# A change to a kernel

A Trainium2 kernel in raw Bass. Each change is traced through the code before it is run; then its result is given, and at the end why.

## The inputs

From the reference program:

~~~python
D_MODEL = 1024
BATCH = 1
SEQ = 512
DEPTH = 1
CONV_DIM = D_MODEL
CONV_KERNEL = 31
SSM_EXPAND = 2
SSM_DIM = SSM_EXPAND * D_MODEL
SSM_HEAD_DIM = 64
SSM_HEADS = SSM_DIM // SSM_HEAD_DIM
SSM_GROUPS = 4
SSM_STATE = 128
SSM_CONV = 4
SSM_CHUNK = 128
SSM_BC = 2 * SSM_GROUPS * SSM_STATE
FFN_DIM = 2816
FFN_CONV = 3
DN_ALPHA = (2 * DEPTH) ** 0.25
DN_BETA = (8 * DEPTH) ** -0.25
LN_EPS = 1e-5
RMS_EPS = 1e-5
IN_SIZES = (2 * CONV_DIM, SSM_DIM, SSM_DIM + SSM_BC, SSM_HEADS, D_MODEL, D_MODEL)
IN_DIM = sum(IN_SIZES)
DEPTH_2 = 2
N_META = 16
MIX_WIDTH = D_MODEL
ATTN_WIDTH = MIX_WIDTH // 2
CONV_WIDTH = MIX_WIDTH - ATTN_WIDTH
HEAD_DIM = 64
N_Q_HEADS = ATTN_WIDTH // HEAD_DIM
N_KV_HEADS = 2
GROUP = N_Q_HEADS // N_KV_HEADS
KV_WIDTH = N_KV_HEADS * HEAD_DIM
CONV_GROUPS = 8
CONV_K = 3
WINDOW = 128
BLOCK = 128
LEAD_PAD = BLOCK - N_META
ROPE_THETA = 500000.0
ROT_DIM = HEAD_DIM // 4
D_FF = 4 * D_MODEL
IN_WIDTH = ATTN_WIDTH + 2 * KV_WIDTH + 3 * CONV_WIDTH
def setup_inputs(seed=0):
    out = dict(first_inputs(seed))
    for name, value in second_inputs(seed + 1).items():
        if name != "x":
            out[name + "_2"] = value
    return out
def setup_inputs(seed=0):
    import zlib
    import numpy as np
    out = dict(_drawn_inputs(seed))
    spreads = {}
    factors = {'conv_dw_b': 4.177,
     'conv_ln_g': 3.74,
     'conv_ln_b': 7.72,
     'ssm_conv_b': 6.191,
     'ssm_d': 6.994,
     'ssm_norm_w': 3.715,
     'ffn_dw_b': 6.411,
     'sinks_2': 8.0}
    for name, (base, spread) in spreads.items():
        noise = np.random.default_rng([zlib.crc32(name.encode()), seed]).standard_normal(out[name].shape)
        drawn = base * np.exp(spread * noise) if base else spread * noise
        out[name] = __import__('jax').numpy.asarray(drawn.astype(out[name].dtype))
    for name, factor in factors.items():
        out[name] = (out[name] * factor).astype(out[name].dtype)
    return out
~~~

## The kernel

This version passes the check below. Parts that the changes do not touch are left out, as marked.

~~~python
import math
from contextlib import ExitStack
import numpy as np
import concourse.bass as bass
from concourse import mybir
F32 = mybir.dt.float32
F32R = mybir.dt.float32r
ALU = mybir.AluOpType
ACT = mybir.ActivationFunctionType
AX_X = mybir.AxisListType.X
P = 128
D = 1024
KD = D // P
T = 512
# ... lines 15 to 18 left out
GH = HEADS // GROUPS
GP = GH // 2
XBC = SSM + 2 * GROUPS * STATE
XT, BT0, CT0, XBCT = SSM // P, SSM // P, SSM // P + GROUPS, XBC // P
TAPS = 31
TAPS_AT = [0, 4, 4, 9, 10, 14, 15, 19, 20, 20]
# ... lines 25 to 35 stand in the diff
LAYERS = 2
X_PARTS = 4
DT_AT = 6
META = 16
L = T + META
# ... lines 41 to 54 left out
        self.name, self.u0, self.z0, self.n, self.nm, self.nk = name, u0, first_tiles, n, nm, nk
# ... lines 56 to 74 left out
WORK, _ = make_plan(True)
# ... lines 76 to 86 left out
    at = 0
# ... lines 88 to 102 left out
def build(nc, xT, metaT, wstream, cols_d, heads_d, const1_d, const2_d, acs_d, outT):
    ctx = ExitStack()
    with ctx:
        sems = {}
        def sem(name):
            sems[name] = ctx.enter_context(nc.semaphore(name))
            return sems[name]
# ... lines 110 to 120 left out
        ahi = fixed("ahi", KD * L, F32R)
        alo = fixed("alo", KD * L, F32R)
        mu, std, rstd = (nc.alloc_sbuf_tensor_at(name, [P, L], F32, offset=top[0] + 4 * L * j)
# ... lines 124 to 126 left out
        def at(name, off, n, dt=F32, parts=P):
            assert R + off + 4 * n <= R_END, (name, R + off + 4 * n - R_END)
            return nc.alloc_sbuf_tensor_at(name, [parts, n], dt, offset=R + off)
        TB = 4 * T
# ... lines 131 to 150 left out
        VW = T + TAPS - 1
        v0 = ssd0 + 23 * TB
        vpad = at("vpad", v0, KD * VW)
        vo0 = v0 + 4 * KD * VW + (-4 * KD * VW) % 64
        vout = at("vout", vo0, KD * T)
        t0 = ssd0 + 16 * TB
        sumsq = [std, rstd, at("sumsq2", t0, T), at("sumsq3", t0 + TB, T)]
        rst = at("rst", t0, T)
# ... lines 159 to 165 stand in the diff
        sig = [mu, std]
        cbm = at("cbm", vo0 + 8 * TB, T)
        m_slot += [at(f"m_slot{s}", vo0 + (2 * s - 2) * TB, T) for s in (2, 3)]
# ... lines 169 to 173 left out
        mixlo = at("mixlo", v0, KD * T, F32R)
        res1 = at("res1", vo0, KD * T)
# ... lines 176 to 178 left out
        res2 = at("res2", (2 * FT + 4) * TB, KD * T)
# ... lines 180 to 216 left out
        PS = ctx.enter_context(nc.psum_tensor("PS", [P, 8 * 512], F32))
        def bank(b, n=512, off=0, parts=P):
            return PS[0:parts, b * 512 + off:b * 512 + off + n]
# ... lines 220 to 255 left out
        def col(name, k):
            a = COLS[name][0]
            if isinstance(k, int):
                return cols[:, a + k:a + k + 1]
            return cols[:, bass.ds(k + a, 1)]
        def cut(t, start, n):
            return t[:, start:start + n] if isinstance(start, int) else t[:, bass.ds(start, n)]
# ... lines 263 to 275 left out
        def norm_sems(name, what="pe act dve hi lo"):
            return {a: sem(f"{name}_{a}") for a in what.split()}
        def after(eng, counter, value):
            eng.wait_ge(counter.sem, value + counter.base)
        n_in, n_conv, n_1, n_2 = ({a: Counter(s) for a, s in norm_sems(name).items()}
# ... lines 281 to 289 left out
        sig_ok, v_ok = sem("sig_ok"), sem("glu_used")
        zs_ok, yg_ok, ysq_ok, ysq_sum = sem("zs_ok"), sem("yg_ok"), sem("ysq_ok"), sem("ysq_sum")
# ... lines 292 to 299 stand in the diff
                                                                      "ffn_hi", "ffn_lo"))
        STEPS = 2 * NB
# ... lines 302 to 307 left out
        norms = {"pre": dict(sq=KD, acc=KD, pe=1, std=1, hi=KD, lo=KD), "attn": dict(hi=4, lo=4),
                 "conv": dict(sq=4, acc=4, pe=1, std=1, dve=4, hi=4, lo=4),
                 "post": dict(sq=KD + 4, acc=KD + 4, pe=2, std=2, dve=2 * KD),
                 "mpre": dict(sq=KD, acc=KD, pe=1, std=1, hi=2 * KD, lo=2 * KD),
                 "mpost": dict(sq=KD + 2, acc=KD + 2, pe=2, std=2, dve=2 * KD)}
        layer_sems = {a: sem(a) for a in per_layer}
        norm_sem = {a: norm_sems(a, " ".join(steps)) for a, steps in norms.items()}
        def layer_counters(l):
# ... lines 316 to 319 left out
            for a, steps in norms.items():
                y["n_" + a] = {e: Counter(s, l * steps[e]) for e, s in norm_sem[a].items()}
# ... lines 322 to 328 stand in the diff
            return k + 1 + (0 if pe_odd else max(k - 1, 0))
        def summed(pe_odd):
            return KD + (0 if pe_odd else KD)
        block = ctx.enter_context(nc.Block())
        def hold(eng, s, value, who):
            if isinstance(s, Counter):
                s, value = s.sem, value + s.base
            if isinstance(value, int):
                assert value >= 0
                if value > 0:
                    eng.wait_ge(s, value)
            else:
                eng.wait_ge(s, value)
                eng.sem_inc(turn[who])
        def units(stage, body, first=0, end=None):
# ... lines 344 to 373 left out
        def _(pool):
            def low(u):
                pool.wait_ge(hi_ready, u + 1)
                pool.wait_ge(lo_ready, u)
                nc.gpsimd.tensor_tensor(wlo[u % 2][:, :], raw[u % 2][:, :], whi[u % 2][:, :].bitcast(F32),
                                        ALU.subtract).then_inc(lo_ready, 1)
            with pool.Fori(0, GROUPS) as g:
                def gated(j):
                    hold(pool, y_ok, g * GP + (j + 1), "pool")
                    hold(pool, zs_ok, 2 * g + (j // 2 + 1), "pool")
                    t = cut(xbc, g * (GP * T) + j * T, T)
# ... lines 385 to 398 stand in the diff
                    after(pool, n["sq"], k + 1)
                    nc.gpsimd.drain()
# ... lines 401 to 406 stand in the diff
            def passes(out, w, blk, hi, lo, first, last):
                wh, wl = (t[:, blk * P:(blk + 1) * P] for t in w)
# ... lines 409 to 411 left out
                for o, h in zip(out, lo):
# ... lines 413 to 435 left out
            def linear(stage, hi, lo, width, parts=1, ready=None, together=0, hooks=None, amid=None,
# ... lines 437 to 439 left out
                def unit(i, s):
# ... lines 441 to 445 left out
                def early(units, ks):
# ... lines 447 to 480 left out
            def spin(turns, b=7):
                for _ in range(turns):
                    nc.tensor.matmul(bank(b, 128, 384), ident, ones, start=True, stop=True)
# ... lines 484 to 486 left out
            def shifted_sums(n, ready, src, sums):
# ... lines 488 to 490 left out
                chunk_sums(src[:, (KD - 1) * T:KD * T], False, True, 7).then_inc(n["pe"].sem, 1)
# ... lines 492 to 524 left out
            def spread(n, pe_odd=True):
                after(pe, n["dve"], summed(pe_odd) + 1)
                for c in range(CHUNKS):
                    row = ident[:, 32 * c:32 * c + 1].to_broadcast([P, P])
# ... lines 529 to 709 left out
            linear(WORK["ssm_out"], yn_hi, yn_lo, T, ready=lambda k: pe.wait_ge(ylo_ok, k + 1), behind=XT // 2)
# ... lines 711 to 720 left out
            for i in range(KD // 2):
                for t in range(2):
                    hold(pe, psum_free[0], (stage.u0 + 1) // 2 + 2 * i + (t - 1), "pe")
                    for s in range(2):
                        slot = stage.slot(s)
                        hold(pe, lo_ready, stage.u0 + 4 * i + (2 * t + s + 1), "pe")
                        for k in range(FT // 2):
# ... lines 728 to 730 left out
                            if (2 * i + t, s, k) == (FIRST, 0, FT // 4):
                                first_mean(n_2, r2_ok, 0)
                            mm = passes([bank(4 + 2 * t)], w2[slot], k, [fhi[:, kk * T:(kk + 1) * T]],
# ... lines 734 to 740 stand in the diff
                    down = WORK[f"down1_{l - 1}"]
                    first_units(stage, [wx[2], w2[stage.slot(1)]], y["n_pre"], every,
                                (2, lambda: sum_half(layers[l - 1]["n_mpost"], 1, KD + 2, down.slot(0) * 4 + 3, every)))
                    unscaled_rest(y["n_pre"], stage, every, 3)
                    after(pe, y["n_pre"]["std"], 1)
                else:
                    unscaled(y["n_pre"], stage, end=3)
# ... lines 748 to 891 left out
        def _(act):
# ... lines 893 to 895 left out
            def split_first(u):
                act.wait_ge(raw_in[u % 2], 16 * (u // 2 + 1))
                nc.scalar.activation(whi[u % 2][:, :], raw[u % 2][:, :], ACT.Copy).then_inc(hi_ready, 1)
            def split_next(stage, i, s):
# ... lines 900 to 905 left out
                nc.scalar.activation(whi[slot][:, :], raw[slot][:, :], ACT.Copy).then_inc(hi_ready, 1)
            def evacuate(stage, body, first=0, end=None):
                def unit(i, s):
                    split_next(stage, i, s)
                    body(i, s, stage.slot(s))
                units(stage, unit, first, end)
            def ln_squares(n, src, beside=None, pe_odd=True):
                for k in range(KD):
# ... lines 914 to 918 left out
                    nc.scalar.activation(sq1[k % 2][:, :], src[:, k * T:(k + 1) * T], ACT.Square).then_inc(n["act"].sem, 1)
# ... lines 920 to 923 left out
            def carried(n, dst, tiles=range(FIRST, KD)):
                for k in tiles:
                    c = slice(k * T, (k + 1) * T)
                    nc.scalar.activation(dst[:, c], alo[:, c].bitcast(F32), ACT.Copy, scale=ALPHA).then_inc(n["hi"].sem, 1)
            def shifted_square(n, src, k):
# ... lines 929 to 931 left out
                nc.scalar.activation(sq1[k % 2][:, :], src[:, k * T:(k + 1) * T], ACT.Square).then_inc(n["act"].sem, 1)
            def shifted_std(n):
                after(act, n["dve"], VAR)
# ... lines 935 to 944 stand in the diff
                    nc.scalar.activation(dst(k), src[:, k * T:(k + 1) * T], func, bias=col(b, k), scale=col(g, k))
                    if hi is not None:
                        drain()
                        nc.scalar.activation(hi[:, k * T:(k + 1) * T], dst(k), ACT.Copy).then_inc(n["hi"].sem, 1)
                    else:
                        drain()
                        fold(layers[0]["n_pre"], "mix_pre_0", k)
            def split_spare(j, u):
                act.wait_ge(raw_in[u % 2], 16 * (u // 2 + 1))
                nc.scalar.activation(wx[j][0][:, :], raw[u % 2][:, :], ACT.Copy).then_inc(hi_ready, 1)
            def split_unit(u, done):
                act.wait_ge(unit_done, done)
                act.wait_ge(raw_in[u % 2], 16 * (u // 2 + 1))
                nc.scalar.activation(whi[u % 2][:, :], raw[u % 2][:, :], ACT.Copy).then_inc(hi_ready, 1)
            def square_half(n, q, h, src, span):
                after(act, n["acc"], q - 1)
                nc.scalar.activation(span.cols(sq3[q % 2], h), src, ACT.Square).then_inc(n["sq"].sem, 1)
            def root_half(n, nk, h, b, span):
                after(act, n["pe"], h + 1)
                nc.scalar.activation(span.cols(std, h), bank(b, span.n // 2), ACT.Sqrt, bias=col("eps6", 0),
                                     scale=1.0 / (nk * P)).then_inc(n["std"].sem, 1)
# ... lines 966 to 969 left out
            def square(n, k, src, span=every):
# ... lines 971 to 973 left out
                nc.scalar.activation(dst if src.shape == dst.shape else split2(dst), src, ACT.Square).then_inc(n["sq"].sem, 1)
            def root(n, nk, b, span=every):
                after(act, n["pe"], 1)
                nc.scalar.activation(span.fit(std[:, 0:span.n]), span.psum(b), ACT.Sqrt, bias=col("eps6", 0),
                                     scale=1.0 / (nk * P)).then_inc(n["std"].sem, 1)
            def fold(n, g, k, span=every):
                t = span.of(hres, k)
                nc.scalar.activation(span.of(ahi, k), t, ACT.Copy, scale=col(g, k)).then_inc(n["hi"].sem, 1)
# ... lines 982 to 994 left out
            def dt_exponential():
# ... lines 996 to 999 left out
                nc.scalar.activation(dtt[2][:, :], dtt[1][:, :], ACT.Exp, scale=-1.0).then_inc(dt_exp, 1)
            stage = WORK["xbc"]
            def xbc_unit(i, s, slot):
                for m in range(2):
                    k = 4 * i + (2 * s + m)
                    nc.scalar.activation(cut(xbc, 2048 * i + (2 * s + m) * T, T), bank(2 * slot + m), ACT.Identity,
                                         bias=col("ssm_b", k), scale=col("ssm_w", 4 * k + 3)).then_inc(conv4_acc, 1)
# ... lines 1007 to 1020 left out
            nc.scalar.activation(tok[:, :], bank(4, 256), ACT.Copy).then_inc(dt_tok, 1)
# ... lines 1022 to 1030 left out
            def x_copy(g, j):
                nc.scalar.activation(x_slot[j % 2][:, :], cut(xbc, g * (GP * T) + j * T, T), ACT.Copy).then_inc(x_ok, 1)
            def group_start(g):
                nc.scalar.activation(b_slot[:, :], cut(xbc, g * T + BT0 * T, T), ACT.Copy).then_inc(b_ok, 1)
# ... lines 1035 to 1045 left out
            for g in range(GROUPS):
# ... lines 1047 to 1066 left out
                def head(q):
# ... lines 1068 to 1075 left out
                    for c in range(CHUNKS):
                        cs = slice(c * CHUNK, (c + 1) * CHUNK)
                        nc.scalar.activation(m_slot[q % 4][:, cs], acs_b[s][:, cs], ACT.Relu,
                                             bias=tok[:, bass.ds(g * GH + (c * 32 + q), 1)], scale=-1.0)
# ... lines 1080 to 1086 left out
                def bt_copy():
                    hold(act, bt_ps, g + 1, "act")
                    hold(act, st_ps, g, "act")
                    nc.scalar.activation(bt_sb[:, 0:384], bank(2, 384), ACT.Copy).then_inc(bt_ok, 1)
# ... lines 1091 to 1129 left out
            def y_high(tiles):
                for k in tiles:
                    act.wait_ge(y_normed, k + 1)
                    nc.scalar.activation(yn_hi[:, k * T:(k + 1) * T], xbc[:, k * T:(k + 1) * T], ACT.Copy
# ... lines 1134 to 1138 left out
            table(ACT.Sqrt)
            act.wait_ge(ss_ps, 1)
            nc.scalar.activation(rst[:, :], bank(4), ACT.Sqrt, bias=col("eps5", 0), scale=1.0 / (GP * P)
# ... lines 1142 to 1176 stand in the diff
            gate(stage, 1, ga)
            ln_squares(n_conv, vout, pe_odd=False)
            gate(stage, 2, ga)
# ... lines 1180 to 1182 left out
            ln_out(n_conv, *conv_out, range(0, 4), False)
            split_next(stage, 1, 1)
            ln_out(n_conv, *conv_out, range(4, KD), False)
            sigmoids(stage, 3, ga)
            def mix_unit(i, s, slot):
                for m in range(2):
                    hold(act, mix_ok, 4 * i + (2 * s + m + 1), "act")
                    c = 2048 * i + (2 * s + m) * T
                    nc.scalar.activation(cut(mixhi, c, T), cut(gb, c, T), ACT.Copy).then_inc(mixhi_ok, 1)
            evacuate(WORK["conv_out"], mix_unit)
            stage_w = WORK["w_o"]
            carried(n_1, res1)
            split_next(stage_w, 0, 0)
            split_next(stage_w, 0, 1)
            table(ACT.Sqrt)
            split_next(stage_w, 1, 0)
            for k in range(KD - 1):
# ... lines 1200 to 1206 stand in the diff
                    k = 2 * i + (s + m * FT)
                    hold(act, flo_ok, 2 * i, "act")
                    nc.scalar.activation(fg[s][m][:, :], bank(2 * slot + m), ACT.Identity, bias=col("ffn_b", k),
                                         scale=col("ffn_w", 3 * k + 2)).then_inc(fa_ok, 1)
# ... lines 1211 to 1213 left out
                nc.scalar.activation(cut(fhi, 2 * T * i + s * T, T), fg[s][1][:, :], ACT.Copy).then_inc(fhi_ok, 1)
            evacuate(stage_u, up_unit)
            stage_d = WORK["ffn_down"]
# ... lines 1217 to 1219 left out
            last = stage_d.n - 1
            for u in range(last):
                split_next(stage_d, u // 2, u % 2)
                if u < KD - FIRST:
                    carried(n_2, res2, [FIRST + u])
                if u % 2 and u // 2 >= FIRST:
                    for k in range(KD)[0 if u // 2 == FIRST else u // 2:u // 2 + 1]:
                        shifted_square(n_2, res2, k)
            split_next(stage_d, last // 2, last % 2)
            shifted_std(n_2)
# ... lines 1230 to 1236 stand in the diff
                stage = WORK[f"in_{l}"]
                near, far = stage.slot(1) * 4, stage.slot(0) * 4
                span, n0 = span_of(l), first_step(l)
                for u in range(3):
                    slot = stage.slot(u % 2)
                    if l and u == 1:
                        for k in range(KD):
                            square(y["n_pre"], k, every.of(hres, k))
# ... lines 1245 to 1275 left out
                def token_rms(b):
# ... lines 1277 to 1280 left out
                    nc.scalar.activation(small[:, 48 + b:49 + b], small[:, 48 + b:49 + b], ACT.Sqrt, bias=col("eps6", 0),
                                         scale=1.0 / 512).then_inc(y["astd_ok"].sem, 1)
                def turned_y(b):
                    after(act, y["yt_ps"], b - n0 // 2 + 1)
                    t0_, skip = max(b * WIN - LEAD, 0), LEAD if b == 0 else 0
                    for j in range(4):
                        o = nc.scalar.activation(ya[:, j * L + t0_:j * L + t0_ + WIN - skip],
                                                 bank(far if b == NB - 1 else far + 3, WIN - skip, j * P + skip), ACT.Copy,
                                                 scale=col(f"attn_g_{l}", j))
# ... lines 1290 to 1333 left out
                def out_half(u, h, m):
# ... lines 1335 to 1340 left out
                    src = bank(split_banks(stage, span, u) + 2 * m + h, span.n // 2)
# ... lines 1342 to 1371 left out
                W = span.n
                for h in range(2):
# ... lines 1374 to 1386 left out
                    def first_relus(s):
                        act.wait_ge(unit_done, stage.u0 + s + 1)
                        for m in range(2):
                            rows = rl[2 * s + m][:, 0:W]
# ... lines 1391 to 1452 left out
        def _(dve):
            drain = nc.vector.drain
            v = nc.vector
            def low(s, n, after_pool=None):
                hold(dve, hi_ready, n + 1, "dve")
                if after_pool is not None:
                    dve.wait_ge(lo_ready, after_pool)
                v.tensor_tensor(wlo[s][:, :], raw[s][:, :], whi[s][:, :].bitcast(F32), ALU.subtract
                                ).then_inc(lo_ready, 1)
            def low_at(u, after_pool=False):
                low(u % 2, u, u if after_pool else None)
            def low_next(stage, i, s):
                low(stage.slot(s), 2 * i + (stage.u0 + s + 2))
            def tap(acc, ps, w, sh, n=T):
                return v.scalar_tensor_tensor(acc[:, sh:n], ps[:, 0:n - sh], w, acc[:, sh:n], ALU.mult, ALU.add)
            def layer_norm(n, src, hi, lo, each=None, pe_odd=True, units=(), late=None, rows=None):
                after(dve, n["pe"], 1)
                for k in range(KD + 1):
                    if k < KD:
                        t = src[:, k * T:(k + 1) * T]
                        v.scalar_tensor_tensor(t, bank(4), -1.0 / D, t, ALU.mult, ALU.add).then_inc(n["dve"].sem, 1)
# ... lines 1474 to 1476 left out
                    elif k > 1 and not pe_odd:
                        after(dve, n["act"], k)
                        drain()
                        v.tensor_tensor(acc1[:, :], acc1[:, :], sq1[(k - 1) % 2][:, :], ALU.add).then_inc(n["dve"].sem, 1)
# ... lines 1481 to 1483 left out
                v.reciprocal(rstd[:, 0:P], std[:, 0:P]).then_inc(n["dve"].sem, 1)
                if rows is None:
                    after(dve, n["pe"], KD + 2 if pe_odd else 3)
                    rows = bank(5)
                else:
                    after(dve, n["act"], KD + 2)
                def act_low(k):
# ... lines 1491 to 1494 left out
                    v.tensor_tensor(lo[:, c], src[:, c], hi[:, c].bitcast(F32), ALU.subtract).then_inc(n["lo"].sem, 1)
                for k in range(KD):
                    t = src[:, k * T:(k + 1) * T]
                    v.tensor_tensor(t, t, rows, ALU.mult).then_inc(n["dve"].sem, 1)
# ... lines 1499 to 1513 left out
            def shifts(n, src, b):
                after(dve, n["pe"], 1)
                drain()
                for k in (FIRST, FIRST + 1, *range(FIRST), *range(FIRST + 2, KD)):
                    o = shift(n, src, k, b)
# ... lines 1519 to 1521 left out
            def square_sum(n, k, sums):
                after(dve, n["act"], k + 1)
                drain()
                v.tensor_tensor(sums[:, :], sq1[0][:, :] if k == 1 else sums[:, :], sq1[k % 2][:, :], ALU.add
                                ).then_inc(square_sums, 1)
            def shifted_sum(src, k, done):
# ... lines 1528 to 1534 stand in the diff
                after(dve, n["pe"], 2)
                v.tensor_scalar(mu[:, 0:P], bank(7, P), 1.0 / D, None, ALU.mult).then_inc(n["dve"].sem, 1)
                drain()
                v.scalar_tensor_tensor(std[:, P:2 * P], mu[:, 0:P], 1.0 / D, bank(7, P), ALU.mult, ALU.mult)
                drain()
                after(dve, n["pe"], 3)
                v.scalar_tensor_tensor(std[:, 2 * P:3 * P], bank(6, P), 1.0 / D, std[:, P:2 * P], ALU.mult, ALU.subtract
# ... lines 1542 to 1558 stand in the diff
                    after(dve, n["hi"], FIRST + k + 1)
                    c = slice(k * T, (k + 1) * T)
                    v.tensor_tensor(lo[:, c], src[:, c], ahi[:, c].bitcast(F32), ALU.subtract).then_inc(n["lo"].sem, 1)
                for k in range(KD):
# ... lines 1563 to 1572 stand in the diff
                        act_low(k - 1)
                if each is None:
                    act_low(KD - 1)
            def add_up(tile, done):
                drain()
                v.tensor_tensor(acc1[:, :], acc1[:, :], tile, ALU.add).then_inc(done, 1)
            def lows(n, k, src, first, span=every):
                after(dve, n["hi"], k + 1)
                v.tensor_tensor(span.of(alo, first + k), src, span.of(ahi, first + k).bitcast(F32), ALU.subtract
                                ).then_inc(n["lo"].sem, 1)
            def add_square(n, k, span=every):
# ... lines 1584 to 1586 left out
                if k == 0:
                    v.tensor_copy(a, q).then_inc(n["acc"].sem, 1)
                else:
                    v.tensor_tensor(a, a, q, ALU.add).then_inc(n["acc"].sem, 1)
# ... lines 1591 to 1594 left out
            def add_square_half(n, q, h, span):
# ... lines 1596 to 1598 left out
                v.tensor_tensor(a, a, span.cols(sq3[q % 2], h), ALU.add).then_inc(n["acc"].sem, 1)
            def residual_half(n, g, span, h, hn, hg, beside):
# ... lines 1601 to 1603 left out
                def low_half(k):
                    if hn is not None:
                        after(dve, hn["hi"], h * KD + k + 1)
                        v.scalar_tensor_tensor(span.half(alo, k, h), span.half(hres, k, h), col(hg, k),
                                               span.half(ahi, k, h).bitcast(F32), ALU.mult, ALU.subtract
                                               ).then_inc(hn["lo"].sem, 1)
                for k in range(KD):
# ... lines 1611 to 1613 left out
                    v.tensor_tensor(r, r, t, ALU.add).then_inc(n["dve"].sem, 1)
# ... lines 1615 to 1619 left out
            def fold(n, g, k, span):
                after(dve, n["hi"], k + 1)
                v.scalar_tensor_tensor(span.of(alo, k), span.of(hres, k), col(g, k), span.of(ahi, k).bitcast(F32),
                                       ALU.mult, ALU.subtract).then_inc(n["lo"].sem, 1)
# ... lines 1624 to 1627 left out
            def residual(n, g, span, each):
                row_scale(n, span)
                for k in range(KD):
# ... lines 1631 to 1633 left out
                    v.tensor_tensor(h, h, t, ALU.add).then_inc(n["dve"].sem, 1)
                    each(k)
            def folding(n, g, span=every):
                def each(k):
                    if k:
                        fold(n, g, k - 1, span)
                    if k == KD - 1:
                        fold(n, g, k, span)
                return each
# ... lines 1643 to 1650 left out
            def long_taps(tiles, a, b, start=None):
                for w in range(a, b) if start is None else [start + k for k in range(a, b)]:
                    drain()
                    for u in tiles:
                        src, acc = cut(vpad, u * VW + w, T), cut(vout, u * T, T)
                        wc = col("conv_w", u * TAPS + w)
                        if isinstance(w, int) and w == 0:
                            v.tensor_scalar(acc, src, wc, col("conv_b", u), ALU.mult, ALU.add)
                        else:
                            v.scalar_tensor_tensor(acc, src, wc, acc, ALU.mult, ALU.add)
# ... lines 1661 to 1700 left out
            def dt_sums():
# ... lines 1702 to 1705 left out
                v.scalar_tensor_tensor(dt_[:, :], q_[:, :], 2.0, x_[:, :], ALU.mult, ALU.add).then_inc(dt_ready, 1)
# ... lines 1707 to 1721 left out
            v.scalar_tensor_tensor(ends[:, 0:128], tok[:, 0:128], -1.0, bank(5, 128), ALU.mult, ALU.add
                                   ).then_inc(end_in, 1)
            units(stage, xbc_unit, DT_AT + 2)
            dve.wait_ge(ends_ok, 1)
# ... lines 1726 to 1732 stand in the diff
                    t = cut(xbc, g * (GP * T) + j * T, T)
                    e = c_slot[j % 2][:, CHUNK:T]
                    v.tensor_tensor(e, bank(2 + j % 2, T - CHUNK, CHUNK), e, ALU.mult)
                    v.scalar_tensor_tensor(t, t, col("ssm_d", g * GP + j), bank(j % 2), ALU.mult, ALU.add)
                    drain()
                    t = cut(xbc, g * (GP * T) + (j * T + CHUNK), T - CHUNK)
                    v.tensor_tensor(t, t, e, ALU.add).then_inc(y_ok, 1)
# ... lines 1740 to 1798 left out
            def gated_sums(tiles):
                for k in tiles:
                    acc = sumsq[k // GP][:, 0:T]
# ... lines 1802 to 1834 left out
            def y_low(k):
# ... lines 1836 to 1839 left out
                v.tensor_tensor(yn_lo[:, c], xbc[:, c], yn_hi[:, c].bitcast(F32), ALU.subtract).then_inc(ylo_ok, 1)
# ... lines 1841 to 1856 left out
            for i in range(0, KD // 2):
                for s in range(2):
                    w0, w1 = (n + 1) // 2 * s, n if s else (n + 1) // 2
                    low_next(stage_s, i, s)
                    long_taps(late_tiles, w0, w0 + 2, n * i + TAPS_GATE)
                    hold(dve, ring_ok, 2 * i + (s + 1), "dve")
                    t = cut(gb, 2 * T * i + s * T, T)
                    v.tensor_tensor(t, t, ring[s][:, :], ALU.mult).then_inc(ring_used, 1)
                    long_taps(late_tiles, w0 + 2, w1, n * i + TAPS_GATE)
                    w = LAST_TAPS[2] + 2 * (2 * i + s)
                    long_taps([KD - 1], w, min(w + 2, TAPS))
            stage_a = WORK["gate_a"]
            drain()
# ... lines 1870 to 1878 stand in the diff
            def mix_unit(i, s):
                slot = stage_c.slot(s)
                g = stage_c.u0 + s + 1
                for m in range(2):
# ... lines 1883 to 1891 left out
                    v.tensor_tensor(cut(gb, c, T), cut(gb, c, T), cut(ga, c, T), ALU.add).then_inc(mix_ok, 1)
# ... lines 1893 to 1900 left out
            def w_o_tile(k):
# ... lines 1902 to 1912 left out
                if m == 0 and k >= FIRST:
                    o.then_inc(n_1["dve"].sem, 1)
                elif m == 1:
                    o.then_inc(psum_free[stage_w.slot(u % 2)], 1)
                    if k >= FIRST:
                        drain().then_inc(n_1["dve"].sem, 1)
# ... lines 1919 to 1942 left out
            def up_unit(i, s):
# ... lines 1944 to 1948 left out
                for m in range(2):
# ... lines 1950 to 1953 left out
                    tap(fg[s][m], bank(2 * slot + m), col("ffn_w", 3 * k), 2).then_inc(
# ... lines 1955 to 1965 left out
            stage_d = WORK["ffn_down"]
            v.memset(acc1[:, :], 0.0)
            def down_tile(k):
# ... lines 1969 to 1974 left out
                dve.wait_ge(unit_done, 2 * k + stage_d.u0 + 2)
# ... lines 1976 to 1978 left out
                else:
                    v.tensor_tensor(res2[:, c], res2[:, c], bank(4 + 2 * t), ALU.add).then_inc(n_2["dve"].sem, 1)
                    drain().then_inc(psum_free[0], 1)
                drain().then_inc(psum_free[1], 1)
                if k < FIRST:
                    v.scalar_tensor_tensor(res2[:, c], alo[:, c].bitcast(F32), ALPHA, res2[:, c], ALU.mult, ALU.add)
                    add_up(res2[:, c], r2_ok)
                if k < KD - 1:
                    low(stage_d.slot(1), 2 * k + stage_d.u0 + 3)
                if FIRST < k < KD - 1:
                    shifted_sum(res2, k, r2_ok)
                if k == FIRST:
                    for q in (1, 2, 3, 4):
                        square_sum(n_2, q, sums_2)
                elif FIRST < k < KD - 1:
# ... lines 1994 to 2000 stand in the diff
                v.memset(vch[:, 0:WIN + LEAD], 0.0)
                v.memset(vtok[:, 0:P], 0.0)
# ... lines 2003 to 2020 left out
                def rope(j):
# ... lines 2022 to 2028 left out
                    v.tensor_tensor(dst, rot[:, 0:L], rot[:, L:2 * L], ALU.add).then_inc(y["rope_ok"].sem, 1)
# ... lines 2030 to 2038 left out
                def conv(j):
                    acc, up_ = yconv[:, j * L:(j + 1) * L], upad[j % 2]
# ... lines 2041 to 2047 left out
                def b_gate(j):
# ... lines 2049 to 2053 left out
                    acc = split2(yconv[:, j * L:(j + 1) * L])
                    drain()
                    v.tensor_tensor(acc, acc, wide(near + 2 * m), ALU.mult).then_inc(y["yc_ok"].sem, 1)
# ... lines 2057 to 2060 left out
                v.tensor_tensor(vt, vt, rstd[:, :], ALU.mult).then_inc(y["vch_ok"].sem, 1)
# ... lines 2062 to 2181 left out
                W = span.n
                for h in range(2):
                    stage = WORK[f"up{h}_{l}"]
                    rl_ok, f_ok, f2hi_ok, f2lo_ok = (y[f"{a}{h}"] for a in ("rl_ok", "f_ok", "f2hi_ok", "f2lo_ok"))
                    def up_body(i, s):
# ... lines 2187 to 2194 left out
                        for m in range(2):
                            c = 4 * W * i + (2 * s + m) * W
                            hold(dve, f2hi_ok, 4 * i + (2 * s + m + 1), "dve")
                            v.tensor_tensor(cut(f2lo, c, W), rl[2 * s + m][:, 0:W], cut(f2hi, c, W).bitcast(F32),
                                            ALU.subtract).then_inc(f2lo_ok.sem, 1)
# ... lines 2200 to 2206 left out
                for u in range(KD - 2):
# ... lines 2208 to 2210 left out
                    v.tensor_tensor(t, t, span.tile(slot, 0), ALU.add).then_inc(psum_free[slot], 1)
# ... lines 2212 to 2264 left out
    def pairs(stage, b, order=None):
# ... lines 2266 to 2308 left out
        "conv_b": _tiles(i["conv_dw_b"][0]), "conv_ln_g": _tiles(i["conv_ln_g"][0]),
        "conv_ln_b": _tiles(i["conv_ln_b"][0]), "ssm_w": taps(i["ssm_conv_w"][0]), "ssm_b": _tiles(i["ssm_conv_b"][0]),
        "ssm_d": _tiles(np.repeat(i["ssm_d"][0], HEAD_P)), "ssm_norm": _tiles(i["ssm_norm_w"][0]),
        "ln1_g": _tiles(i["ln1_g"][0]), "ln1_b": _tiles(i["ln1_b"][0]), "ffn_w": taps(i["ffn_dw_w"][0]),
# ... lines 2313 to 2375 left out
~~~

## The check

Each version is built for the chip and then run in the instruction-level simulator with its race detector on. The run must end, and the outputs must be finite and agree with the reference within bounds. A version can fail by a data race, a semaphore race, a deadlock, NaN or inf, wrong values, a read of memory that it has not written, or a refusal by the build. The simulator fills memory that was never written with NaN and refuses most reads of bytes that still belong to an earlier tile.

## Change 1, to the kernel above

~~~diff
--- before.py
+++ after.py
@@ -25,11 +25,7 @@
 LAST_TAPS = [9, 13, 16]
 LOWS_AT = (3, 10)
 TAPS_GATE = 3
-POOL_TILE = KD - 2
 FIRST_TAPS = 3
-POOL_TAPS = 3
-POOL_TURNS = KD
-POOL_ENDS = 1 + POOL_TURNS * POOL_TAPS
 FFN = 2816
 FT = FFN // P
 ALPHA = 2.0 ** 0.25
@@ -159,7 +155,6 @@
         ring = [at(f"ring{s}", t0 + s * TB, T) for s in range(2)]
         ysq = [at(f"ysq{s}", t0 + (4 + s) * TB, T) for s in range(2)]
         ysq4 = [at(f"ysq4{s}", ssd0 + b * TB, T) for s, b in enumerate((4, 5, 6, 11))]
-        prod = ysq + [at("prod2", v0, T)]
         sq1 = ysq
         acc1 = at("acc1", t0 + 6 * TB, T)
         sums_1, sums_2 = at("sums_1", t0, T), at("sums_2", t0 + 7 * TB, T)
@@ -292,8 +287,7 @@
         ss_ps, ss_std, ss_rec, ss_bc = sem("ss_ps"), sem("ss_std"), sem("ss_rec"), sem("ss_bc")
         y_normed, yhi_ok, ylo_ok = sem("y_normed"), sem("yhi_ok"), sem("ylo_ok")
         xin_ok, vout_ok = sem("xin_ok"), sem("vout_ok")
-        prod_ok, prod_used, vout_first, ring_ok, ring_used = (sem(a) for a in (
-            "tap_prod", "tap_used", "tap_first", "ring_ok", "ring_used"))
+        ring_ok, ring_used = sem("ring_ok"), sem("ring_used")
         mix_ok, mixhi_ok, mixlo_ok = sem("mix_ok"), sem("mixhi_ok"), sem("mixlo_ok")
         r1_ok, r2_ok, square_sums = sem("r1_ok"), sem("r2_ok"), sem("square_sums")
         fa_ok, ft_ok, fs_ok, ff_ok, fhi_ok, flo_ok = (sem(a) for a in ("ffn_acc", "ffn_tap0", "ffn_silu", "ffn_prod",
@@ -322,7 +316,7 @@
             return y
         layers = [layer_counters(l) for l in range(LAYERS)]
         FIRST = KD // 2
-        SHIFTED, REST, VAR, RECIP = KD, KD + 2, KD + 3, KD + 4
+        SHIFTED, REST, VAR, RECIP, OFF = KD, KD + 2, KD + 3, KD + 4, KD + 5
         def square_read(n, k):
             return (n is n_2) * (KD - 2) + max(k, 1)
         def centred(k, pe_odd):
@@ -385,14 +379,6 @@
                     nc.gpsimd.tensor_tensor(t, t, zs[j][:, :], ALU.mult).then_inc(yg_ok, 1)
                 for j in range(GP):
                     gated(j)
-            pool.wait_ge(vout_first, 1)
-            with pool.Fori(0, POOL_TURNS // 2) as i:
-                for s in range(2):
-                    for w in range(POOL_TAPS):
-                        acc = vout[:, POOL_TILE * T:(POOL_TILE + 1) * T]
-                        hold(pool, prod_ok, 2 * POOL_TAPS * i + (POOL_TAPS * s + w + 1), "pool")
-                        nc.gpsimd.drain()
-                        nc.gpsimd.tensor_tensor(acc, acc, prod[w][:, :], ALU.add).then_inc(prod_used, 1)
             def add_squares(n, span):
                 a = acc2[:, 0:span.n]
                 for k in range(1, KD):
@@ -401,6 +387,7 @@
                     nc.gpsimd.tensor_tensor(a, sq3[0][:, 0:span.n] if k == 1 else a, sq3[k % 2][:, 0:span.n], ALU.add
                                             ).then_inc(n["acc"].sem, 2 if k == 1 else 1)
             low(WORK["ffn_up"].u0 + 1)
+            low(WORK["in_0"].u0 + 1)
             add_squares(layers[0]["n_pre"], every)
         @block.tensor
         def _(pe):
@@ -734,7 +721,7 @@
                                         [flo[:, kk * T:(kk + 1) * T]], kk == 0, kk == FT - 1)
                         mm.then_inc(unit_done, 1)
             shifted_rows(n_2, r2_ok, res2, sums_2)
-            spin(16, 6)
+            spin(11, 6)
             for l, y in enumerate(layers):
                 stage = WORK[f"in_{l}"]
                 if l:
@@ -935,10 +922,10 @@
                 nc.scalar.activation(std[:, 0:P], std[:, 2 * P:3 * P], ACT.Sqrt, bias=col("eps5", 0)
                                      ).then_inc(n["act"].sem, 1)
             def shifted_copies(n):
-                after(act, n["pe"], 4)
-                nc.scalar.activation(mu[:, 0:T], bank(4), ACT.Copy).then_inc(n["act"].sem, 1)
                 after(act, n["pe"], 5)
                 nc.scalar.activation(rstd[:, 0:T], bank(5), ACT.Copy).then_inc(n["act"].sem, 1)
+                after(act, n["dve"], OFF)
+                nc.scalar.activation(mu[:, 0:T], bank(4), ACT.Copy).then_inc(n["act"].sem, 1)
             def ln_out(n, src, g, b, func, dst, hi, tiles=range(KD), pe_odd=True, count=None):
                 for k in tiles:
                     after(act, n["dve"], (summed(pe_odd) + 1 if count is None else count) + k + 1)
@@ -1142,35 +1129,16 @@
                                  ).then_inc(ss_std, 1)
             sigmoids(stage, 0, gb, 4)
             gate(stage, 1, gb)
-            def products(ns, start=0):
-                for n in ns:
-                    if not isinstance(start, int) or n >= POOL_TAPS:
-                        hold(act, prod_used, start + (n - POOL_TAPS + 1), "act")
-                    tap = start + (n + 1)
-                    nc.scalar.activation(prod[n % POOL_TAPS][:, :], cut(vpad, tap + POOL_TILE * VW, T), ACT.Copy,
-                                         scale=col("conv_w", tap + POOL_TILE * TAPS)).then_inc(prod_ok, 1)
-            nc.scalar.activation(vout[:, POOL_TILE * T:(POOL_TILE + 1) * T], vpad[:, POOL_TILE * VW:POOL_TILE * VW + T],
-                                 ACT.Identity, bias=col("conv_b", POOL_TILE), scale=col("conv_w", POOL_TILE * TAPS)
-                                 ).then_inc(vout_first, 1)
-            early = 3 * POOL_TAPS - 1
-            products(range(0, 2 * POOL_TAPS - 1))
             y_high(range(0, 3))
             gate(stage, 2, gb)
             y_high(range(3, 9))
             gate(stage, 3, gb)
             y_high(range(9, XT))
-            products(range(2 * POOL_TAPS - 1, early))
             def ssm_out_unit(i, s, slot):
                 hold(act, ring_used, 2 * i, "act")
                 nc.scalar.activation(ring[s][:, :], bank(2 * slot), ACT.Copy).then_inc(psum_free[slot], 1)
                 drain().then_inc(ring_ok, 1)
-            def ssm_out_unit_tap(i, s, slot):
-                ssm_out_unit(i, s, slot)
-                products(range(early + s * POOL_TAPS, early + (s + 1) * POOL_TAPS), 2 * POOL_TAPS * i)
-            stage = WORK["ssm_out"]
-            evacuate(stage, ssm_out_unit_tap, 0, POOL_TURNS - 3)
-            products(range(POOL_TURNS * POOL_TAPS - 1, POOL_TURNS * POOL_TAPS))
-            evacuate(stage, ssm_out_unit, POOL_TURNS - 3, stage.n)
+            evacuate(WORK["ssm_out"], ssm_out_unit)
             stage = WORK["gate_a"]
             conv_out = (vout, "conv_ln_g", "conv_ln_b", ACT.Silu, lambda k: vout[:, k * T:(k + 1) * T], chi)
             gate(stage, 0, ga)
@@ -1200,7 +1168,7 @@
                 shifted_square(n_1, res1, k)
             split_next(stage_w, 1, 1)
             shifted_std(n_1)
-            ln_out(n_1, res1, "ln1_g", "ln1_b", ACT.Identity, lambda k: res1[:, k * T:(k + 1) * T], ahi, count=RECIP)
+            ln_out(n_1, res1, "ln1_g", "ln1_b", ACT.Identity, lambda k: res1[:, k * T:(k + 1) * T], ahi, count=OFF)
             stage_u = WORK["ffn_up"]
             def up_unit(i, s, slot):
                 for m in range(2):
@@ -1230,7 +1198,7 @@
             act.wait_ge(meta_in, 16)
             hview = [hres[:, k * L + META:(k + 1) * L] for k in range(KD)]
             shifted_copies(n_2)
-            ln_out(n_2, res2, "ln2_g", "ln2_b", ACT.Identity, lambda k: hview[k], None, count=RECIP)
+            ln_out(n_2, res2, "ln2_g", "ln2_b", ACT.Identity, lambda k: hview[k], None, count=OFF)
             for l, y in enumerate(layers):
                 after(act, y["pad_ok"], 1)
                 act.dma_start(const2[:, :], const2_d).then_inc(const2_in, 16)
@@ -1528,7 +1496,7 @@
                 a = src[:, FIRST * T:(FIRST + 1) * T] if k == FIRST + 1 else acc1[:, :]
                 drain()
                 v.tensor_tensor(acc1[:, :], a, src[:, k * T:(k + 1) * T], ALU.add).then_inc(done, 1)
-            def shifted_norm(n, src, lo, each, rows, copied, unit=None):
+            def shifted_norm(n, src, lo, each, rows, copied):
                 t = src[:, (KD - 1) * T:KD * T]
                 drain()
                 v.tensor_tensor(sq1[(KD - 1) % 2][:, :], t, t, ALU.mult).then_inc(n["dve"].sem, 1)
@@ -1542,17 +1510,14 @@
                                        ).then_inc(n["dve"].sem, 1)
                 after(dve, n["act"], KD)
                 v.reciprocal(rstd[:, 0:P], std[:, 0:P]).then_inc(n["dve"].sem, 1)
-                def rest_off(k):
+                def rest_off(k, row):
                     t = src[:, k * T:(k + 1) * T]
-                    v.tensor_tensor(t, t, rows[1], ALU.subtract)
+                    return v.tensor_tensor(t, t, row, ALU.subtract)
+                after(dve, n["pe"], 4)
+                rest_off(0, bank(4))
+                rest_off(1, bank(4)).then_inc(n["dve"].sem, 1)
                 if copied:
                     after(dve, n["act"], KD + 1)
-                else:
-                    after(dve, n["pe"], 4)
-                rest_off(0)
-                rest_off(1)
-                if copied:
-                    after(dve, n["act"], KD + 2)
                 else:
                     after(dve, n["pe"], 5)
                 def act_low(k):
@@ -1563,10 +1528,10 @@
                     t = src[:, k * T:(k + 1) * T]
                     drain()
                     v.tensor_tensor(t, t, rows[0], ALU.mult).then_inc(n["dve"].sem, 1)
-                    if k == 0 and unit is not None:
-                        low_at(unit)
+                    if k == 0 and copied:
+                        after(dve, n["act"], KD + 2)
                     if k < KD - 2:
-                        rest_off(k + 2)
+                        rest_off(k + 2, rows[1])
                     if each is not None:
                         each(k)
                     elif k:
@@ -1726,7 +1691,7 @@
             dve.wait_ge(conv4_out, XBCT)
             dve.wait_ge(scratch_in, 32)
             stage = WORK["z_glu"]
-            late_tiles = [u for u in range(2, KD, 2) if u != POOL_TILE]
+            late_tiles = [u for u in range(2, KD, 2)]
             for g in range(0, GROUPS):
                 def y_out(j):
                     hold(dve, y_mm, g * GH + 2 * (j + 1), "dve")
@@ -1870,9 +1835,6 @@
             for u in (*late_tiles, KD - 1):
                 add_up(vout[:, u * T:(u + 1) * T], vout_ok)
             low_at(stage_a.u0 + 2)
-            dve.wait_ge(prod_used, POOL_TURNS * POOL_TAPS)
-            long_taps([POOL_TILE], POOL_ENDS, TAPS)
-            add_up(vout[:, POOL_TILE * T:(POOL_TILE + 1) * T], vout_ok)
             low_at(stage_a.u0 + 3)
             layer_norm(n_conv, vout, chi, clo, pe_odd=False, units=(stage_a.u0 + 4,), late=(4, stage_a.u0 + 5))
             stage_c = WORK["conv_out"]
@@ -1994,7 +1956,7 @@
                     square_sum(n_2, k, sums_2)
             for k in range(KD):
                 down_tile(k)
-            shifted_norm(n_2, res2, None, folding(layers[0]["n_pre"], "mix_pre_0"), (rstd[:, 0:T], mu[:, 0:T]), True, stage_d.u0 + stage_d.n + 1)
+            shifted_norm(n_2, res2, None, folding(layers[0]["n_pre"], "mix_pre_0"), (rstd[:, 0:T], mu[:, 0:T]), True)
             for l, y in enumerate(layers):
                 v.memset(qpad[:, :].rearrange("p (j t) -> p j t", j=4)[:, :, 0:LEAD], 0.0)
                 v.memset(kpad[:, 0:WIN + LEAD], 0.0)
~~~

### Trace

1. The hunks, in order.
- Constants `POOL_*` removed.
- `prod` removed; no allocation added.
- Semaphores `prod_ok`, `prod_used`, `vout_first` removed.
- `OFF = KD + 5` = 13 added.
- Pool tap loop on `vout` tile 6 removed.
- Pool gains `low(WORK["in_0"].u0 + 1)`: `hi_ready`, `lo_ready`, `wlo`, `raw`, `whi`.
- PE `spin(16, 6)` becomes `spin(11, 6)`, bank 6.
- `shifted_copies` copies `rstd` (bank 5) first, then `mu` (bank 4) after `n["dve"]` reaches `OFF`.
- ACT `products` and the first tap of tile 6 removed; `ssm_out` evacuated in one call.
- Both `ln_out` counts go from `RECIP` to `OFF`.
- `shifted_norm` loses `unit`, reads bank 4 directly for tiles 0 and 1, and gains one `n["dve"]` increment.
- `late_tiles` now holds tile 6.
- The vector tail for tile 6 removed.
- The `n_2` call drops its `unit` argument.

2. Tile 6 of the long convolution. `range(2, KD, 2)` gives [2, 4, 6]; before, it was [2, 4]. `long_taps` starts each tile in its list at `w == 0` with `tensor_scalar(acc, src, wc, col("conv_b", u), ...)`, which replaces the ACT write that raised `vout_first`. The printed late calls pass the whole list. The call that issues tap 0 for `late_tiles` is left out. Does `vout_ok` keep its total? Before: 2, 4, 7, then 6, four `add_up` calls. After: 2, 4, 6, 7, also four. The sum in `acc1` only changes order. `vpad` tile 6 is read at `6 * VW + w`, with `VW` = 542 and w up to 30, ending at 6·542 + 30 + 512 = 7·542, inside the tile.

3. Waits that leave with the removed blocks. Pool: `vout_first`, `prod_ok`. ACT: `prod_used`. Vector: `dve.wait_ge(prod_used, 24)`. All three ordered only the `prod` buffers and `vout` tile 6. The `prod` buffers aliased `ysq` and the start of `vpad`; these lose writers and gain none. The wait on `prod_used` also implied, for the vector engine, that the pool's gated loop was finished; `y_low` comes earlier on the vector queue and consumes `xbc` downstream of that loop, by lines partly left out. The writer of `vpad` tile 6 is also among the lines left out. `evacuate(WORK["ssm_out"], ssm_out_unit)` with `first=0, end=None` covers the units that the two old calls covered as 0..5 and 5..`stage.n`.

4. The `n["dve"]` count in `shifted_norm`. `SHIFTED` = 8; the square of the last tile gives 9; the `mu` line gives `REST` = 10; the variance gives `VAR` = 11; the reciprocal gives `RECIP` = 12. The new `rest_off(1, bank(4)).then_inc` gives 13 = `OFF`. The multiplies give 14 for k = 0, 18 for k = 4, 21 for k = 7. `ln_out` waits for `count + k + 1` = 14, 18, 21. The counts agree for both `n_1` and `n_2`, since the added increment is unconditional. PE waits on counts up to 12 are unmoved. Any wait on counts past 12 in the PE code would lie in lines left out.

5. Bank 4 for `n_2` (`copied` true). The vector engine now reads it after `after(dve, n["pe"], 4)`, the same count that guarded the old ACT copy of bank 4. The Trainium skill, "PSUM — Partial Sum Buffer", states that two engines on one bank and quadrant collide even when both only read. Can the ACT copy of bank 4 overlap the vector reads? `after(act, n["dve"], OFF)` holds it until the second subtract completes; the first was issued before it on the same queue, which that page calls strict FIFO. Each subtract has one PSUM input, which is legal on the vector engine. Meanwhile ACT reads bank 5 and PE spins on bank 6, different banks. The last reader of bank 4 is still ACT, followed by `ln_out`, so later PE reuse keeps its chain. For `n_1` (not copied) the old code waited on `pe` 4 and then 5 as now; its call is left out, and it cannot have passed `unit` in a way the diff would leave untouched without breaking, which is not visible.

6. The `n_2["act"]` count. Seven squares and `shifted_std` give `KD` = 8, which the reciprocal waits for. Now `rstd` is 9 and `mu` is 10. The vector engine waits for `KD + 1` = 9 before the first multiply by `rows[0]` = `rstd[:, 0:T]`, and for `KD + 2` = 10 before `rest_off(2, rows[1])` reads `mu[:, 0:T]`. Both match the swapped order. Is there a cycle? ACT: `pe` 5, copy, `dve` 13, copy. Vector: `pe` 4, increment to 13, `act` 9, multiply (14), `act` 10. Count 13 needs no ACT copy, and `pe` 5 needs the reciprocal at 12 at most, so the chain ends.

7. Overwrites. ACT writes `mu[:, 0:T]` over the `mu[:, 0:P]` that PE spreads into bank 4; count 13 follows `pe` 4, so that read has finished. ACT writes `rstd[:, 0:T]` after `pe` 5, the guard it had before. Tiles 0 and 1 are subtracted and then multiplied with `drain()` at the head of each trip; `rest_off(k + 2)` covers tiles 2 to 7 for k = 0 to 5, each with a drain before its multiply.

8. The moved low split. The old unit was `stage_d.u0 + stage_d.n + 1`; the new is `WORK["in_0"].u0 + 1`. Call U = `stage_d.u0 + stage_d.n`. In the printed order `in_0` follows `ffn_down`, which makes `in_0.u0` = U; the plan itself is left out. Pool waits `hi_ready >= U + 2` and `lo_ready >= U + 1`, then increments to U + 2. Is `hi_ready` reached? ACT's `split_next(stage_d, last // 2, last % 2)` precedes `shifted_std`, and `low_next` shows the look-ahead of 2, so the last call splits unit U + 1. `lo_ready >= U + 1` orders the pool increment behind the vector's low of unit U. `wlo[(U+1) % 2]` was last read by unit U − 1; the old vector write had the same `hi_ready` wait, and the wait inside `split_next` is left out.

9. The next increment of `lo_ready`. Unit U + 2 is presumably lowered by the vector engine; if it carried no `after_pool`, its increment could race with the pool's, and PE's wait for U + 2 could be met by either. Is there an order through the slots? `first_units(stage, [wx[2], w2[stage.slot(1)]], ...)` and `split_spare` show spare buffers used at this stage for `l` > 0, and `split_spare` waits only on `raw_in`. Unit U + 2 uses `raw[U % 2]`, whose reload needs the low of unit U, not of U + 1. For `l` = 0 the path is `unscaled(y["n_pre"], stage, end=3)`; if three units run early with a spare slot, the vector low of U + 2 is ordered behind the pool only by lines left out. `split_unit` does wait on `unit_done`, but whether unit U being done implies the low of U + 1 is settled only by lines left out. The deciding lines, in the vector layer loop, are not printed, and the diff adds no `after_pool` there.

10. Weighing. Steps 2 to 8 show matching counts and no cycle. The riskiest printed access is the vector read of bank 4 beside ACT's copy, closed by `after(act, n["dve"], OFF)`. The open point is `lo_ready`: the diff moves one increment to the pool, guards it from below with `pool.wait_ge(lo_ready, u)`, and adds nothing that holds the vector engine's increment for U + 2 behind it. Previously program order on one queue did so, and the helper `after_pool` exists for exactly this hand-over. An order through PE would lie in lines left out, while the split of U + 2 waits for unit U. The forecast is a semaphore race on `lo_ready`, with a pass the next most likely result.

Verdict before the run: it fails with a semaphore race (chance of passing: 45 in 100).

### Result

The version passed the check. It also gave the right result on a Trainium2 chip.

## Why change 1 passed

A near version failed with a data race:

~~~text
PsumBankConflict: PSUM bank conflict (core 0): Activation READ(PS) and the earlier DVE READ(PS) both use PSUM bank 4, partitions 0-31, and nothing orders them: the earlier instruction is DVE instruction #983 and engine Activation is only synchronized with DVE instructions through #980.
Prior Instruction I-17973 : DVE TensorTensor out=[dt.float32@res2_124_set+512:[[4096, 128], [1, 512]]] in=[dt.float32@res2_124_set+512:[[4096, 128], [1, 512]], dt.float32@PS_set+2048:[[4096, 128], [1, 512]]] op=AluOpType.subtract 
[cut]
~~~

From that version to this one (the hunks that bear on the fault; one other is left out):

~~~diff
--- before.py
+++ after.py
@@ -317,5 +317,5 @@
         layers = [layer_counters(l) for l in range(LAYERS)]
         FIRST = KD // 2
-        SHIFTED, REST, VAR, RECIP = KD, KD + 2, KD + 3, KD + 4
+        SHIFTED, REST, VAR, RECIP, OFF = KD, KD + 2, KD + 3, KD + 4, KD + 5
         def square_read(n, k):
             return (n is n_2) * (KD - 2) + max(k, 1)
@@ -923,8 +923,8 @@
                                      ).then_inc(n["act"].sem, 1)
             def shifted_copies(n):
-                after(act, n["pe"], 4)
-                nc.scalar.activation(mu[:, 0:T], bank(4), ACT.Copy).then_inc(n["act"].sem, 1)
                 after(act, n["pe"], 5)
                 nc.scalar.activation(rstd[:, 0:T], bank(5), ACT.Copy).then_inc(n["act"].sem, 1)
+                after(act, n["dve"], OFF)
+                nc.scalar.activation(mu[:, 0:T], bank(4), ACT.Copy).then_inc(n["act"].sem, 1)
             def ln_out(n, src, g, b, func, dst, hi, tiles=range(KD), pe_odd=True, count=None):
                 for k in tiles:
@@ -1169,5 +1169,5 @@
             split_next(stage_w, 1, 1)
             shifted_std(n_1)
-            ln_out(n_1, res1, "ln1_g", "ln1_b", ACT.Identity, lambda k: res1[:, k * T:(k + 1) * T], ahi, count=RECIP)
+            ln_out(n_1, res1, "ln1_g", "ln1_b", ACT.Identity, lambda k: res1[:, k * T:(k + 1) * T], ahi, count=OFF)
             stage_u = WORK["ffn_up"]
             def up_unit(i, s, slot):
@@ -1199,5 +1199,5 @@
             hview = [hres[:, k * L + META:(k + 1) * L] for k in range(KD)]
             shifted_copies(n_2)
-            ln_out(n_2, res2, "ln2_g", "ln2_b", ACT.Identity, lambda k: hview[k], None, count=RECIP)
+            ln_out(n_2, res2, "ln2_g", "ln2_b", ACT.Identity, lambda k: hview[k], None, count=OFF)
             for l, y in enumerate(layers):
                 after(act, y["pad_ok"], 1)
@@ -1513,9 +1513,12 @@
                 def rest_off(k, row):
                     t = src[:, k * T:(k + 1) * T]
-                    v.tensor_tensor(t, t, row, ALU.subtract)
+                    return v.tensor_tensor(t, t, row, ALU.subtract)
                 after(dve, n["pe"], 4)
                 rest_off(0, bank(4))
-                rest_off(1, bank(4))
-                after(dve, n["pe"], 5)
+                rest_off(1, bank(4)).then_inc(n["dve"].sem, 1)
+                if copied:
+                    after(dve, n["act"], KD + 1)
+                else:
+                    after(dve, n["pe"], 5)
                 def act_low(k):
                     after(dve, n["hi"], FIRST + k + 1)
~~~

The change makes the vector engine read PSUM bank 4 directly, in `rest_off(0, bank(4))` and `rest_off(1, bank(4))`, while `shifted_copies` still copies that bank to `mu` on ACT. The deciding rule is in the Trainium skill, "PSUM — Partial Sum Buffer": two engines on one bank and quadrant collide even when both only read. The message applies the same rule.

In the near version both engines waited only for `n["pe"]` 4. The message names the pair: an Activation read of bank 4 and I-17973, the subtract on `res2` at +512 (tile 1) reading `PS_set+2048` (4 × 512). ACT was synchronized through DVE #980, the subtract is #983. The kernel before the change had no such pair for `n_2`, because the subtracts read the SBUF copy `mu[:, 0:T]`.

This version closes it with `rest_off(1, bank(4)).then_inc(n["dve"].sem, 1)`, which raises the count to `OFF` = 13, and `after(act, n["dve"], OFF)` ahead of the copy. The extra increment moves the multiplies to counts 14 through 21, hence `count=OFF` in both `ln_out` calls. The swapped copies make `rstd` count `KD + 1` and `mu` count `KD + 2`, as the vector waits expect. Count 13 needs no ACT copy, so no cycle forms.

The trace in hindsight. Steps 4 to 7 recount correctly, and step 5 closed the real risk. Step 9 opened a suspicion on `lo_ready`, admitted "The deciding lines, in the vector layer loop, are not printed", and began from "presumably lowered by the vector engine". Step 10 then turned it into a finding: the diff "adds nothing that holds the vector engine's increment for U + 2 behind it". It assumed that the unprinted call had no such wait and no other chain, although no printed line shows an unordered increment.

The printed lines leaned the other way: `low` and `low_at` already take `after_pool`, the pool's `low` waits `pool.wait_ge(lo_ready, u)`, and `low(WORK["ffn_up"].u0 + 1)` is an earlier hand-over of the same shape. Which line orders the next increment is not printed; the run reported no race. With every printed access closed, the forecast should have been a pass with this point left open.

To carry over. When a change lets a second engine read a PSUM bank directly, find the increment on its last read and the wait in the other reader, then recount every later wait on that semaphore. When an increment moves to another engine and the next increment's code is not printed, list it as open rather than forecasting a race from it.
